# A change to a kernel

A Trainium2 kernel in raw Bass. Each change is traced through the code before it is run; then its result is given, and at the end why.

## The inputs

From the reference program:

~~~python
D_MODEL = 1024
BATCH = 1
SEQ = 256
DEPTH = 2
CONV_DIM = 512
CONV_WIDTH = 3
NSA_HEADS = 8
NSA_GROUPS = 2
HEADS_PER_GROUP = NSA_HEADS // NSA_GROUPS
HEAD_DIM = 64
ROT_DIM = HEAD_DIM // 4
ROPE_THETA = 500000.0
CMP_BLOCK = 32
CMP_STRIDE = 16
CMP_HIDDEN = 256
SLC_BLOCK = 64
N_SELECT = 16
WINDOW = 512
MEM_LEN = 256
MEM_HEADS = 4
MEM_HEAD_DIM = 128
D_FF = 2816
Q_BLOCK = 128
EPS = 1e-6
NEG = -1e30
BIG = 1e30
SPLIT_SIZES = (CONV_DIM, CONV_DIM, CONV_DIM, NSA_HEADS * HEAD_DIM, 6 * NSA_GROUPS * HEAD_DIM, 3 * NSA_HEADS, MEM_HEADS * MEM_HEAD_DIM, 3 * D_MODEL)
MIX_IN = 3 * CONV_DIM + NSA_HEADS * HEAD_DIM + 6 * NSA_GROUPS * HEAD_DIM + 3 * NSA_HEADS + MEM_HEADS * MEM_HEAD_DIM + 3 * D_MODEL
RMS_EPS = 1e-6
SSD_HEAD_DIM = 64
SSD_D_INNER = D_MODEL
SSD_HEADS = SSD_D_INNER // SSD_HEAD_DIM
SSD_GROUPS = 4
SSD_D_STATE = 128
SSD_CONV = 4
SSD_CHUNK = 256
SSD_CONV_DIM = SSD_D_INNER + 2 * SSD_GROUPS * SSD_D_STATE
DIL_HEAD_DIM = 64
DIL_HEADS_PER_GROUP = 8
def setup_inputs(seed=0):
    out = dict(first_inputs(seed))
    for name, value in second_inputs(seed + 1).items():
        if name != "x":
            out[name + "_2"] = value
    return out
def setup_inputs(seed=0):
    import zlib
    import numpy as np
    out = dict(_drawn_inputs(seed))
    spreads = {}
    factors = {'mem_norm': 6.194,
     'cmp_pos_k': 8.0,
     'cmp_k_b1': 31.362,
     'cmp_v_b1': 8.0,
     'even_conv_b_2': 8.0,
     'even_ssd_norm_w_2': 2.826,
     'even_q_norm_2': 8.0,
     'even_k_norm_2': 8.0,
     'odd_norm_w_2': 8.0,
     'odd_q_norm_2': 8.0,
     'odd_k_norm_2': 8.0}
    for name, (base, spread) in spreads.items():
        noise = np.random.default_rng([zlib.crc32(name.encode()), seed]).standard_normal(out[name].shape)
        drawn = base * np.exp(spread * noise) if base else spread * noise
        out[name] = jnp.asarray(drawn.astype(out[name].dtype))
    for name, factor in factors.items():
        out[name] = (out[name] * factor).astype(out[name].dtype)
    return out
~~~

## The kernel

This version passes the check below. Parts that the changes do not touch are left out, as marked.

~~~python
from contextlib import ExitStack
import concourse.bass as bass
import numpy as np
from concourse import mybir
F32 = mybir.dt.float32
F32R = mybir.dt.float32r
I32 = mybir.dt.int32
ALU = mybir.AluOpType
ACT = mybir.ActivationFunctionType
AX = mybir.AxisListType
P = 128
SEQ, NT = 256, 2
# ... lines 13 to 17 left out
HD = 64
# ... lines 19 to 23 left out
SSD_H, DIL_H, MOBA_H = 16, 24, 16
# ... lines 25 to 28 left out
CHUNK, SLOTS = 3072, 4
# ... lines 30 to 43 left out
AT_OUT = AT_BRANCH + BRANCH_CHUNKS
AT_FFN2 = AT_OUT + OUT_CHUNKS
LAYER_CHUNKS = AT_FFN2 + FFN_CHUNKS
EVEN_IN, EVEN_OUT = 22, 4
ODD_B, ODD_A, ODD_OUT = 8, 3, 3
AT_EA = DEPTH * LAYER_CHUNKS
AT_EO = AT_EA + EVEN_IN
AT_OB = AT_EO + EVEN_OUT
AT_OA = AT_OB + ODD_B
AT_OO = AT_OA + ODD_A
CHUNKS = AT_OO + ODD_OUT
LAST_SLOT = (LAYER_CHUNKS - 1) % SLOTS
assert LAYER_CHUNKS % SLOTS == 0 and CHUNKS % SLOTS == 0
UNIT, HIGHS = CHUNK // 3, 6
AHEAD, AHEAD_2 = 2, 3
U_FFN1, U_A, U_B, U_GATE = (3 * at for at in (AT_FFN1, AT_A, AT_B, AT_GATE))
U_BRANCH, U_FFN2 = 3 * AT_BRANCH, 3 * AT_FFN2
U_EVEN, U_OB, U_OA = (3 * at for at in (AT_EA, AT_OB, AT_OA))
U_OUT, U_EO, U_OO = (3 * at for at in (AT_OUT, AT_EO, AT_OO))
N_OUT, N_EO, N_OO = KD, 12, 8
N_BRANCH = 12
N_FFN, N_A, N_B, N_GATE, N_OB, N_OA = 3 * FT, 24, 3, 24, 24, 8
EARLY_GATES = 4
AB_UNITS = [*range(U_A, U_A + N_A), *range(U_B, U_B + N_B)]
GATE_UNITS = [*range(U_GATE, U_GATE + N_GATE)]
BRANCH_UNITS = [*range(U_BRANCH, U_BRANCH + N_BRANCH)]
OUT_UNITS = [*range(U_OUT, U_OUT + N_OUT)]
LAYER_SPLIT = [*range(U_FFN1, U_FFN1 + N_FFN), *AB_UNITS, *GATE_UNITS, *BRANCH_UNITS, *OUT_UNITS,
               *range(U_FFN2, U_FFN2 + N_FFN)]
def even_order():
    def block(c):
        return [("eb", c, j) for j in range(4)]
    def tiles(kind, some):
# ... lines 77 to 85 stand in the diff
TAIL_SPLIT = [*range(U_EVEN, U_EVEN + N_EVEN), *range(U_EO, U_EO + N_EO), *range(U_OB, U_OB + N_OB),
              *range(U_OA, U_OA + N_OA), *range(U_OO, U_OO + N_OO)]
TAIL_OB = N_EVEN + N_EO
EO_ORDER = [8, 9, 10, *range(8), 11]
EO_PARTS = {8: 0, 9: 1, 10: 2, 11: 7}
MERGED_GROUPS = [(0, 4), (4, 6), (6, 8)]
Q_TURNS, K_TURNS = ((0,), (1, 2), (3,), (4, 5)), ((6,), (7, 8), (9,), (10, 11))
assert 3 * LAYER_CHUNKS % HIGHS == 0 and U_B % HIGHS <= HIGHS - N_B
PLACES = 4
def place(u):
    for kind, first, n in (("gate", U_GATE, N_GATE), ("branch", U_BRANCH, N_BRANCH)):
        if first <= u < first + n:
            return kind, (u - first) % PLACES
    if U_OUT <= u < U_OUT + N_OUT:
        return "out", u - U_OUT
    if U_EO <= u < U_EO + N_EO:
        return ("ring", u - U_EO - 4) if 4 <= u - U_EO < 7 else ("even_out", u - U_EO)
    if U_OO <= u < U_OO + N_OO:
        return ("ring", u - U_OO - 2) if u - U_OO >= 4 else ("odd_out", u - U_OO)
    return "ring", u % HIGHS
def held_before(u):
    kind, at = place(u)
    if kind == "out":
        return GATE_UNITS[-1] if at < 3 else BRANCH_UNITS[-1]
    if kind == "even_out":
        return U_EVEN if at < 2 else U_EVEN + N_EVEN - 1
    if kind == "odd_out":
        return U_OB + N_OB - 1
    return None
def occupants(units, before):
    last = {place(u): n for n, u in zip(range(-HIGHS, 0), before)}
    free_at = []
    for n, u in enumerate(units):
# ... lines 119 to 124 left out
LAYER_ROOM = occupants(LAYER_SPLIT, LAYER_SPLIT[-HIGHS:])
TAIL_ROOM = occupants(TAIL_SPLIT, LAYER_SPLIT[-HIGHS:])
BANKS = {"G": 2, "T": 2, "Y": 4}
FIRST_BANK = {"G": 0, "T": 2, "Y": 4}
# ... lines 129 to 135 left out
EVEN_UNITS = [("dil", h, 0) for h in range(8)]
ODD_UNITS = [("moba", p, 0) for p in range(MOBA_H // 2)]
Y_STEPS = (7, 8, 10, 12)
LAG = {"mix": 2, "dil": 2, "moba": 1}
SCORE_BUFFERS = 3
BRANCHES = {"nsa": 2, "mem": 1, "dil": 3, "moba": 2}
# ... lines 142 to 147 left out
class Jobs:
# ... lines 149 to 152 left out
    def add(self, ring, *name):
        at = FIRST_BANK[ring] + self.turn[ring] % BANKS[ring]
        self.turn[ring] += 1
        self.put(at, *name)
    def put(self, bank, *name):
        self.number[name] = (bank, self.count[bank])
        self.count[bank] += 1
# ... lines 160 to 163 left out
    def four(self, name):
        for j in range(4):
            self.add("Y", name, j)
    def attention(self, tag, units):
        lag = LAG[tag]
        for s in range(len(units) + lag + 1):
# ... lines 170 to 178 left out
            if s > lag and units[s - lag - 1][2] == 0:
                self.add("Y", "PV", tag, s - lag - 1)
# ... lines 181 to 185 left out
            self.add("T", "gT", i)
        self.four(("ffn_out", f))
def layer_jobs():
    j = Jobs()
    j.ffn(0)
    for h in range(4):
        j.add("G", "mk", h)
    j.norm("mix")
    for i in range(NT):
        j.add("Y", "mv", i)
    for kind, at in MIX_TILES:
        j.add("G", kind, at)
    for kind, at in ROPED:
        j.add("T", "rot", kind, at)
    for i in range(NT):
        j.add("Y", "tok", i)
    for c in range(2):
        j.add("G", "hid", c)
    for n in range(EARLY_GATES):
        j.add("G", "gate", *divmod(n, 3))
    for name in (("hidT", 0), ("hidT", 1), ("cmp_kv",), ("cmp_S", 0), ("cmp_S", 1), ("cmp_PT",)):
        j.add("T", *name)
    j.attention("mix", MIX_UNITS)
    for m in range(KD):
        for b in range(3):
            j.add("G", "branch", m, b)
    j.four("mixed")
    j.ffn(1)
    assert all(j.turn[r] % BANKS[r] == 0 for r in BANKS), j.turn
    return j
def tail_jobs():
    j = Jobs()
# ... lines 218 to 226 stand in the diff
        j.add("T", "xs", n)
    for n in range(12):
        j.add("T", "qkT", "dil", n)
    for g in range(4):
        j.add("G", "cb", g)
# ... lines 232 to 241 stand in the diff
    for n in range(4):
        j.add("T", "yT", n)
    j.four("even_out")
    j.norm("odd")
    for c in range(6):
        for i in range(NT):
            j.add("Y", "ob", c, i)
    for n in range(8):
        j.add("T", "qkT", "moba", n)
    for s in range(MOBA_H // 2):
        for b in range(2):
            j.add("G", "S", "moba", s, b)
            j.add("T", "PT", "moba", s, b)
        j.put(4 + s % 2, "og", s)
        j.put(6 + s % 2, "PV", "moba", s)
    j.four("odd_out")
    return j
FRONT = Jobs()
FRONT.norm("mem")
LAYER, TAIL = layer_jobs(), tail_jobs()
CONST = {
    "ident": P, "inv": 1, "causal": 384, "dil0": 384, "dil1": 384, "dil2": 384, "reach": 384,
    "cmp_add": 2 * NCMP, "cmp_one": 2 * NCMP, "upto": P, "ones": P, "rotate": P,
    "cos2": 2 * ROT, "sin2": 2 * ROT,
}
PARAM = {
    "g1": KD, "gm": KD, "g2": KD, "gmem": KD, "convw": CF * 3, "posk": 32, "posv": 32,
    "b1k": 2, "b1v": 2, "w2k": 2 * HD, "w2v": 2 * HD,
}
PARAM2 = {
    "ge": KD, "go": KD, "gssd": KD, "cw": 64, "cb": 16, "dtb": SSD_H, "alog": SSD_H, "dskip": SSD_H,
    "qn_dil": HD, "kn_dil": HD, "qn_moba": HD, "kn_moba": HD,
# ... lines 274 to 281 left out
def build(nc, weights, par, par2, const, posts, x_in, mem_in, pos_in, out):
    ctx = ExitStack()
    with ctx:
        def sb(name, shape, dt=F32):
            return ctx.enter_context(nc.sbuf_tensor(name, shape, dt))
        def sem(name):
            return ctx.enter_context(nc.semaphore(name))
# ... lines 289 to 296 left out
        class Job:
            def __init__(self, *name, plus=0):
                part = FRONT if name in FRONT.number else LAYER if name in LAYER.number else TAIL
                self.at, n = part.number[name]
                self.bank = psum[:, self.at, :]
                before = 0 if part is FRONT else lay[0] * LAYER.count[self.at] + FRONT.count[self.at]
                self.round = before + n + plus
                self.full, self.free = full[self.at], free[self.at]
            def wait_empty(self, eng):
                eng.wait_ge(self.free, self.round + 1)
            def wait_full(self, eng):
                eng.wait_ge(self.full, self.round + 1)
            def wait_emptied(self, eng):
                eng.wait_ge(self.free, self.round + 2)
# ... lines 311 to 313 left out
        class Split:
            def __init__(self, u, it=0):
                tail = u >= U_EVEN
                table, room = (TAIL_SPLIT, TAIL_ROOM) if tail else (LAYER_SPLIT, LAYER_ROOM)
                if not tail and u >= 3 * LAYER_CHUNKS:
                    n = len(LAYER_SPLIT) + table.index(u - 3 * LAYER_CHUNKS)
                    free_at = n - HIGHS + 1
# ... lines 321 to 328 left out
                self.room = before + (free_at + HIGHS)
# ... lines 330 to 334 left out
        def high_part(eng, u, it=0):
            unit = Split(u, it)
            eng.wait_ge(w_full[unit.slot], unit.arrived)
            eng.wait_ge(h_room, unit.room)
            eng.activation(unit.high, unit.raw, ACT.Copy).then_inc(h_ready, 1)
        def low_part(eng, u, it=0):
            unit = Split(u, it)
            eng.wait_ge(h_ready, unit.count)
            eng.tensor_tensor(unit.low, unit.raw, unit.high.bitcast(F32), ALU.subtract).then_inc(l_ready, 1)
# ... lines 344 to 430 left out
        V = r2.take(NT, DIL_H * HD)
# ... lines 432 to 437 left out
        Z = gpost
        egT = act[:, :, :, :].rearrange("p a b t -> p (a b) t")
# ... lines 440 to 451 left out
        H_ring = region_r[:, 0:HIGHS * UNIT]
        highs = [H_ring[:, s * UNIT:(s + 1) * UNIT] for s in range(HIGHS)]
# ... lines 454 to 550 left out
        def unit_base(tag):
            return {"mix": lay[0] * len(MIX_UNITS), "dil": DEPTH * len(MIX_UNITS),
                    "moba": DEPTH * len(MIX_UNITS) + len(EVEN_UNITS)}[tag]
        def prob_tiles(kind, s, b):
# ... lines 555 to 557 left out
            elif kind == "dil":
# ... lines 559 to 562 left out
        def scores_of(kind, s):
            n = s % SCORE_BUFFERS
            if kind == "dil":
# ... lines 566 to 575 left out
        def probs_of(kind, s):
            if kind == "mem":
                return [((0, SEQ), 0), ((SEQ, 2 * SEQ), 1)]
            if kind == "dil":
# ... lines 580 to 582 left out
        block = ctx.enter_context(nc.Block())
        @block.sync
# ... lines 585 to 608 left out
        @block.gpsimd
        def _(pool):
# ... lines 611 to 614 left out
            def lows(units):
                for u in units:
                    low_part(pool, u)
            lows(range(U_FFN1, U_FFN1 + AHEAD))
            def body():
                for j, slot in enumerate((0, 1, 0)):
                    norm_low(1 + j + 3 * lay[0])
                    if j == 2:
                        low_part(pool, U_FFN2 + AHEAD_2)
# ... lines 624 to 637 left out
        @block.tensor
        def _(pe):
            lay[0] = 0
            used = []
            def mm(bank, lhsT, rhs, start, stop, signal=None):
# ... lines 643 to 645 left out
                elif used:
                    ins.then_inc(used.pop(0), 1)
            def turn(bank, tile, signal=None):
# ... lines 649 to 651 left out
                elif used:
# ... lines 653 to 884 left out
            def mixer(k):
# ... lines 886 to 926 left out
                ws = [H_ring[:, U_B % HIGHS * UNIT:(U_B % HIGHS + N_B) * UNIT], ring_r[:, AT_B % SLOTS, :]]
# ... lines 928 to 1080 left out
            def heads_turned(tag, some, tiles):
                for n in some:
                    qk, f = divmod(2 * n, tiles)
                    job = Job("qkT", tag, n)
                    job.wait_empty(pe)
                    base = 4 if tag == "moba" else 0
                    pe.wait_ge(qk_ready, base + 2 * qk + 2)
                    for t in range(2):
                        for i in range(NT):
                            turn(job.bank[:, t * SEQ + i * P:t * SEQ + (i + 1) * P],
                                 QK[:, qk, i, (f + t) * P:(f + t + 1) * P], job.full if t and i else None)
# ... lines 1092 to 1101 left out
            def even_unit(*name):
                return U_EVEN + EVEN_AT[name]
            def even_tile(kind, t):
                u = even_unit(kind, t)
                split_feature(Job(kind, t), u)
                if u % 3 == 2 or u == last_even:
                    used.append(w_used[u // 3 % SLOTS])
            def even_block(c, weave=lambda j: None):
                token_block("eb", c, even_unit("eb", c, 0), last_even, weave)
            def first_rows(i, some):
                for kk in some:
                    u = even_unit("eb", 0, kk // 2)
                    unit, job = Split(u), Job("eb", 0, i)
# ... lines 1115 to 1130 left out
            for t in range(0, 5):
                even_tile("xbc", t)
            even_block(1)
            for t in range(5, 10):
                even_tile("xbc", t)
            even_block(2)
            for t in range(10, 16):
                even_tile("xbc", t)
            unit = Split(even_unit("dt"))
            pe.wait_ge(l_ready, unit.count)
            for i in range(NT):
                job = Job("dt", i)
                job.wait_empty(pe)
                for kk in range(KD):
                    products(job.bank[:, 0:SSD_H], [h[:, i, kk, :] for h in (hH, hL)],
                             [w[:, kk * SSD_H:(kk + 1) * SSD_H] for w in (unit.high, unit.low)],
                             kk == 0, kk == KD - 1, job.full if kk == KD - 1 else None)
            unit_used(even_unit("dt"), last_even)
            even_block(3)
            pe.wait_ge(conv_act, 16)
            for n in range(4):
                i, half = n // 2, n % 2
                job = Job("xs", n)
                job.wait_empty(pe)
                for kk in range(4):
                    turn(job.bank[:, kk * P:(kk + 1) * P], xbcT[:, 4 * half + kk, i * P:(i + 1) * P],
                         job.full if kk == 3 else None)
            def state_products(some):
                for g in some:
                    job = Job("cb", g)
                    job.wait_empty(pe)
                    b_, c_ = xbcT[:, 8 + g, :], xbcT[:, 12 + g, :]
                    mm(job.bank[:, 0:SEQ], b_[:, 0:P], c_, True, True)
                    mm(job.bank[:, SEQ:3 * P], b_[:, P:SEQ], c_[:, P:SEQ], True, True, job.full)
            even_block(4)
            state_products((0, 1))
            even_block(5)
# ... lines 1168 to 1175 stand in the diff
            a = dts[:, 7, :].rearrange("p (i h) -> p i h", i=NT)
            mm(job.bank[:, 0:SSD_H], C("upto"), a[:, 0, :], True, True)
            mm(job.bank[:, SSD_H:2 * SSD_H], C("ones"), a[:, 0, :], True, False)
            mm(job.bank[:, SSD_H:2 * SSD_H], C("upto"), a[:, 1, :], False, True, job.full)
            job.wait_emptied(pe)
            acs = dts[:, 2, :].rearrange("p (i h) -> p i h", i=NT)
            job = Job("acsT")
            job.wait_empty(pe)
# ... lines 1184 to 1205 stand in the diff
                    job.wait_empty(pe)
                    for hh in range(2):
                        h = 2 * n + hh
# ... lines 1209 to 1217 stand in the diff
                        h = 2 * (n - 1) + hh
                        e, cols = ebuf[:, (n - 1) % 2, hh, :], slice(h % 8 * HD, (h % 8 + 1) * HD)
                        j0, j1 = outs[h // 8], outs[2 + h // 8]
                        if h % 8 == 0:
                            j0.wait_empty(pe)
                            j1.wait_empty(pe)
                        last = h % 8 == 7
                        mm(j0.bank[:, cols], e[:, 0:P], xdt[:, 0, h * HD:(h + 1) * HD], True, True,
                           j0.full if last else None)
                        mm(j1.bank[:, cols], e[:, P:2 * P], xdt[:, 0, h * HD:(h + 1) * HD], True, False)
                        mm(j1.bank[:, cols], e[:, 2 * P:3 * P], xdt[:, 1, h * HD:(h + 1) * HD], False, True,
                           j1.full if last else None)
            all_emptied(pe, [("qkT", "dil", n) for n in range(12)])
            def head_tile(qk, tile, half):
                return QK[half * HD:(half + 1) * HD, qk, :, tile * P:(tile + 1) * P]
# ... lines 1233 to 1239 stand in the diff
                    job = Job("yT", 2 * i + half)
                    job.wait_empty(pe)
                    for kk in range(4):
                        f = 4 * half + kk
                        turn(job.bank[:, kk * P:(kk + 1) * P], ysb[:, i, f * P:(f + 1) * P],
                             job.full if kk == 3 else None)
            def even_rows(i, some):
                def split_done(n):
                    kk = EO_ORDER[n]
                    pe.wait_ge(eL_ready, EO_PARTS.get(kk, 3 + kk // 4) + 1)
                project_rows("even_out", U_EO, 12, lambda n: (evenH[:, EO_ORDER[n], :], evenL[:, EO_ORDER[n], :]),
                             split_done, i, some)
            states_turned(0)
            even_rows(0, range(3))
            states_turned(1)
            even_rows(0, range(3, 12))
            pe.wait_ge(eL_ready, len(EO_PARTS) + 4)
            even_rows(1, range(12))
            norm("odd", 8)
            normed("odd")
            parted(7)
            def odd_block(c):
                token_block("ob", c, U_OB + 4 * c, None)
            for c in range(5):
                odd_block(c)
            heads_turned("moba", range(4), 8)
            odd_block(5)
            heads_turned("moba", range(4, 8), 8)
            all_emptied(pe, [("qkT", "moba", n) for n in range(8)])
            last = len(ODD_UNITS) - 1
            def odd_rows(i, some):
                project_rows("odd_out", U_OO, 8, lambda kk: (oddH[:, kk, :], oddL[:, kk, :]),
# ... lines 1272 to 1277 left out
            def first_rows(s):
                if s == last + 1:
                    odd_rows(0, range(0, 4))
                elif s == last + 2:
                    odd_rows(0, range(4, 6))
            attention("moba", ODD_UNITS,
                      lambda s, b: odd_qkT[b * HD:(b + 1) * HD, s, :],
                      lambda s, b: odd_qkT[b * HD:(b + 1) * HD, 8 + s, :],
                      lambda s, b: [V[:, n, (2 * s + b) * HD:(2 * s + b + 1) * HD] for n in range(NT)],
# ... lines 1287 to 1290 left out
        @block.scalar
        def _(act_):
# ... lines 1293 to 1296 left out
            def norm(k, source=x, after=None, tiles=range(NT)):
                for i in tiles:
# ... lines 1299 to 1301 left out
                    elif source is x:
# ... lines 1303 to 1320 left out
            def split(first, lo, hi):
                for u in range(first + lo, first + hi):
                    high_part(act_, u)
# ... lines 1324 to 1329 left out
            def ffn(f, k):
# ... lines 1331 to 1333 left out
                split(first, AHEAD_2 + 1 if f else AHEAD, HIGHS)
# ... lines 1335 to 1339 left out
                def body(it):
                    for c in range(SLOTS):
                        silu(c, it)
                        for n in range(3):
                            high_part(act_, first + HIGHS + 3 * c + n, it)
# ... lines 1345 to 1355 left out
            def copy(job, dst, src, func=ACT.Copy, **kw):
                job.wait_full(act_)
                act_.activation(dst, src, func, **kw).then_inc(job.free, 1)
            def attention(tag, units, extra=None):
# ... lines 1360 to 1371 left out
                def evacuate(s, branches):
                    kind = units[s][0]
                    for b in branches:
# ... lines 1375 to 1382 left out
                        copy(job, PTs[:, s % 2, b * 384:b * 384 + n], job.bank[:, 0:n])
# ... lines 1384 to 1393 left out
            def mixer(k):
                def memory_keys(h):
                    job = Job("mk", h)
                    copy(job, mkT[:, h, :], job.bank[:, 0:SEQ])
# ... lines 1398 to 1403 left out
                for u in AB_UNITS[:HIGHS]:
                    high_part(act_, u)
# ... lines 1406 to 1409 left out
                for i in range(NT):
                    job = Job("mv", i)
                    copy(job, mv[:, i, :], job.bank)
                for n, (kind, at) in enumerate(MIX_TILES):
                    if 1 <= n < len(AB_UNITS) - HIGHS + 1:
                        high_part(act_, AB_UNITS[n + HIGHS - 1])
                    job = Job(kind, at)
                    if kind == "u":
                        copy(job, usb[:, at % 2, :], job.bank[:, 0:SEQ])
                    elif (kind, at) in ROPED:
                        copy(job, rope_in[:, ROPED.index((kind, at)), :], job.bank[:, 0:SEQ])
                    elif kind == "qm":
                        copy(job, qmT[:, at, :], job.bank[:, 0:SEQ])
                for i in range(NT):
# ... lines 1424 to 1426 left out
                    copy(job, gate[:, i, :], job.bank[:, 2 * P:2 * P + 24], ACT.Sigmoid)
                Job("cg", CF - 1).wait_emptied(act_)
                for c in range(2):
                    job = Job("hid", c)
                    copy(job, usb[0:2 * NCMP, c, :], job.bank[0:2 * NCMP, 0:256])
                    if c == 0:
                        for u in GATE_UNITS[:3]:
                            high_part(act_, u)
# ... lines 1435 to 1459 left out
                copy(job, vc, job.bank[:, HD:3 * HD].rearrange("p (g d) -> p g d", g=2))
                def gate_copy(n):
                    job = Job("gate", *divmod(n, 3))
                    copy(job, sg[:, n, :], job.bank[:, 0:SEQ], ACT.Sigmoid)
# ... lines 1464 to 1467 left out
                for n in (3, 4):
                    high_part(act_, GATE_UNITS[n])
                act_.wait_ge(cmp_sub, lay[0] + 1)
                act_.activation(cs, cs, ACT.Exp, scale=SCALE).then_inc(cmp_exp, 1)
                for n in (2, 3):
                    high_part(act_, GATE_UNITS[n + 3])
                    gate_copy(n)
                def gates(s):
                    for n in gates_at(s):
                        if n + 3 < N_GATE:
                            high_part(act_, GATE_UNITS[n + 3])
                        gate_copy(n)
                    if s == 1:
                        job = Job("cmp_PT")
                        copy(job, PcT, job.bank.rearrange("p (g t) -> p g t", g=2))
                    if s in Y_STEPS:
                        branch_high(Y_STEPS.index(s))
                    if s >= len(MIX_UNITS):
                        high_part(act_, BRANCH_UNITS[s - len(MIX_UNITS)])
                def branch_high(g):
# ... lines 1488 to 1491 left out
                    elif g == 1:
# ... lines 1493 to 1497 left out
                for n in range(2):
                    branch_high(4 + n)
                    high_part(act_, BRANCH_UNITS[2 + n])
                table(ACT.Sqrt)
                for u in BRANCH_UNITS[PLACES:] + OUT_UNITS[:3]:
                    high_part(act_, u)
# ... lines 1504 to 1510 left out
                for u in OUT_UNITS[3:5]:
                    high_part(act_, u)
                merged_high(2)
                for u in OUT_UNITS[5:]:
                    high_part(act_, u)
# ... lines 1516 to 1526 left out
            act_.activation(small[:, 14:15], eps, ACT.Copy).then_inc(h_room, HIGHS - 1)
# ... lines 1528 to 1538 left out
            def highs_to(n):
                for u in TAIL_SPLIT[highs_done[0]:min(n, N_EVEN)]:
                    high_part(act_, u)
                highs_done[0] = max(highs_done[0], n)
# ... lines 1543 to 1550 left out
            def tiles_convolved(some):
                for t in some:
                    highs_to(EVEN_AT["xbc", t] + HIGHS)
                    job = Job("xbc", t)
                    copy(job, xp[:, t % 2, 3:3 + SEQ], job.bank[:, 0:SEQ])
                    if t >= 1:
                        convolved(t - 1)
            def block_copied(c, turned=((), (), (), ()), root_at=None):
                for j in range(4):
                    if j == root_at:
                        qk_root(1, 0, DIL_H)
                    highs_to(EVEN_AT["eb", c, j] + HIGHS)
                    for n in turned[j]:
                        qk, f = divmod(2 * n, 12)
                        job = Job("qkT", "dil", n)
                        copy(job, QK[:, qk, :, f * P:(f + 2) * P].rearrange("p i (t c) -> p t i c", t=2),
                             job.bank.rearrange("p (t i c) -> p t i c", t=2, i=NT), scale=A2(("qs_dil", "ks_dil")[qk]))
                for i in range(NT):
                    job = Job("eb", c, i)
                    if c < 6:
                        copy(job, QK[:, c // 3, i, c % 3 * 512:(c % 3 + 1) * 512], job.bank)
                    elif c < 9:
                        copy(job, V[:, i, (c - 6) * 512:(c - 5) * 512], job.bank)
                    else:
                        copy(job, Z[:, i, (c - 9) * 512:(c - 8) * 512], job.bank)
            norm_parts("even", [0])
            highs_to(HIGHS - 1)
            norm_parts("even", [1])
            highs_to(HIGHS)
            act_.wait_ge(conv_done, 1)
            act_.wait_ge(gains_ready, 1)
            block_copied(0)
            tiles_convolved(range(0, 5))
            block_copied(1)
            tiles_convolved(range(5, 10))
            block_copied(2)
            tiles_convolved(range(10, 16))
            convolved(15)
            dt3 = dts[:, :, :].rearrange("p k (i h) -> p k i h", i=NT)
            for i in range(NT):
                job = Job("dt", i)
                copy(job, dt3[:, 0, i, :], job.bank[:, 0:SSD_H])
            block_copied(3, root_at=2)
            for n in range(4):
                i, half = n // 2, n % 2
                job = Job("xs", n)
                copy(job, xtok[:, i, half * 512:(half + 1) * 512], job.bank)
            block_copied(4)
            own(act_.activation(neg_a, A2("alog"), ACT.Exp))
            act_.wait_ge(dt_abs, 1)
            act_.activation(dts[:, 2, :], dts[:, 2, :], ACT.Exp, scale=-1.0).then_inc(dt_exp, 1)
            block_copied(5)
# ... lines 1603 to 1628 stand in the diff
            def mixed_high(kk):
                for head in (2 * (kk - 8), 2 * (kk - 8) + 1):
# ... lines 1631 to 1636 stand in the diff
                    act_.wait_ge(y_sq, 1)
                    act_.activation(stat[:, 1, 0:8], stat[:, 0, 0:8], ACT.Sqrt, bias=eps, scale=1.0 / 256)\
                        .then_inc(y_std, 1)
                    high_part(act_, U_EO + 7)
                if s == 9:
                    high_part(act_, U_EO + 8)
                    mixed_high(8)
                    mixed_high(9)
            attention("dil", EVEN_UNITS, even_highs_made)
            mixed_high(10)
            for n in range(4):
                i, half = n // 2, n % 2
                Job("yT", n).wait_emptied(act_)
                some = slice(4 * half, 4 * half + 4)
                act_.activation(evenH[:, some, i * P:(i + 1) * P], even_mixedT[:, some, i * P:(i + 1) * P], ACT.Copy)\
                    .then_inc(eH_ready, 1)
                if n < 3:
                    high_part(act_, U_EO + 9 + n)
            mixed_high(11)
            table(ACT.Sqrt)
            norm(8, after="even_out", tiles=[0])
            split(U_OB, 0, AHEAD)
            norm(8, after="even_out", tiles=[1])
            norm_parts("odd")
            for c in range(6):
                split(U_OB, AHEAD if c == 0 else 4 * c + 4, min(4 * c + 8, N_OB + 4))
                for i in range(NT):
                    job = Job("ob", c, i)
                    dst = QK[:, c // 2, i] if c < 4 else V[:, i, :]
                    copy(job, dst[:, c % 2 * 512:(c % 2 + 1) * 512], job.bank)
                if c in (2, 4):
                    qk_root(2, c // 4, MOBA_H)
                if c >= 4:
                    for n in range(4 * (c - 4), 4 * (c - 4) + 4):
                        job = Job("qkT", "moba", n)
                        copy(job, odd_qkT[:, 2 * n:2 * n + 2, :], job.bank.rearrange("p (t s) -> p t s", t=2),
# ... lines 1673 to 1677 left out
            def out_gates(s):
                if s + 4 < N_OA:
                    high_part(act_, U_OA + s + 4)
                for n in odd_out_at.get(s, ()):
                    high_part(act_, U_OO + n)
                if s >= 4:
                    mixed_high(s - 4)
                if s < N_OA:
                    job = Job("og", s)
                    copy(job, ogT[:, s, :], job.bank[:, 0:SEQ])
# ... lines 1688 to 1695 left out
        @block.vector
        def _(dve):
# ... lines 1698 to 1732 left out
            def split(first, lo, hi):
                for u in range(first + lo, first + hi):
                    low_part(dve, u)
# ... lines 1736 to 1752 left out
            def ffn(f, k, gain):
# ... lines 1754 to 1758 left out
                split(first, ahead, HIGHS)
# ... lines 1760 to 1786 left out
                def lows(c, it):
                    for n in range(3):
                        low_part(dve, first + HIGHS + 3 * c + n, it)
# ... lines 1790 to 1806 left out
            def attention(tag, units, evacuate, extra=None):
                base = unit_base(tag)
                def front(s):
# ... lines 1810 to 1814 left out
                    for b in range(BRANCHES[kind]):
# ... lines 1816 to 1822 left out
                        mask = C(f"dil{b}") if kind == "dil" else C("causal")
                        if kind == "dil":
# ... lines 1825 to 1836 left out
                    if kind == "dil":
# ... lines 1838 to 1875 left out
            def mixer(k, p):
# ... lines 1877 to 1881 left out
                for u in AB_UNITS[:HIGHS]:
                    low_part(dve, u)
# ... lines 1884 to 1899 left out
                for n, (kind, at) in enumerate(MIX_TILES):
                    if 1 <= n < len(AB_UNITS) - HIGHS + 1:
                        low_part(dve, AB_UNITS[n + HIGHS - 1])
# ... lines 1903 to 1915 left out
                    elif kind == "bg":
# ... lines 1917 to 1920 left out
                    elif kind in ("kc", "vc"):
# ... lines 1922 to 2000 left out
                for m in range(KD):
                    for b in range(3):
                        if (m, b) == (6, 1):
                            dve.wait_ge(l_ready, Split(U_OUT).count - 1)
                        if (m, b) in out_lows:
                            low_part(dve, OUT_UNITS[out_lows[m, b]])
# ... lines 2007 to 2022 left out
                for u in OUT_UNITS[3:5]:
                    low_part(dve, u)
                dve.wait_ge(merged, KD * lay[0] + KD)
                merged_low(2)
                for u in OUT_UNITS[5:]:
                    low_part(dve, u)
# ... lines 2029 to 2080 left out
            def lows_to(n):
                for u in TAIL_SPLIT[lows_done[0]:min(n, N_EVEN)]:
                    low_part(dve, u)
                lows_done[0] = max(lows_done[0], n)
# ... lines 2085 to 2089 left out
            lows_to(HIGHS - 1)
# ... lines 2091 to 2097 left out
            for t in range(16):
                lows_to(EVEN_AT["xbc", t] + 4)
# ... lines 2100 to 2164 left out
            def even_copied(qk, i):
                for c in range(3):
                    Job("eb", 3 * qk + c, i).wait_emptied(dve)
# ... lines 2168 to 2196 left out
                dve.tensor_tensor(dt3[:, 7], dt3[:, 6], bc(neg_a, 1, NT), ALU.mult).then_inc(a_ready, 1)
            def states_masked(some):
                for g in some:
                    job = Job("cb", g)
                    job.wait_full(dve)
                    dve.tensor_tensor(cbm[:, g, :], job.bank[:, 0:384], C("reach"), ALU.mult).then_inc(job.free, 1)
            def stepped():
                dt3 = dts[:, :, :].rearrange("p k (i h) -> p k i h", i=NT)
                all_emptied(dve, [("xs", n) for n in range(4)])
                own.settle()
                for i in range(NT):
                    ins = dve.tensor_tensor(xdt[:, i, :].rearrange("p (h d) -> p h d", h=SSD_H),
                                            xtok[:, i, :].rearrange("p (h d) -> p h d", h=SSD_H),
                                            bc(dt3[:, 6, i], 2, HD), ALU.mult)
                    if i:
                        ins.then_inc(xdt_ready, 1)
            def skipped():
                for i in range(NT):
                    own(dve.tensor_tensor(yt[:, i, :].rearrange("p (h d) -> p h d", h=SSD_H),
                                          xtok[:, i, :].rearrange("p (h d) -> p h d", h=SSD_H),
                                          bc(A2("dskip"), 2, HD), ALU.mult))
            EVEN_STEPS = {("squares", 0, 0): 34, ("squares", 0, 1): 36, ("normed", 0, 0): 38, ("normed", 0, 1): 40,
                          ("squares", 1, 0): 48, ("squares", 1, 1): 50, ("normed", 1, 0): 52, ("normed", 1, 1): 55}
            def even_between(*step):
                if step == ("squares", 1, 0):
                    states_masked((2, 3))
                lows_to(EVEN_STEPS[step])
                if step == ("normed", 0, 1):
                    time_steps()
                    states_masked((0, 1))
                    lows_to(42)
                    stepped()
                    lows_to(46)
# ... lines 2230 to 2236 stand in the diff
                cols = slice(half * 512, (half + 1) * 512)
                Job("scan", 2 + half).wait_full(dve)
                for i in range(NT):
                    job = Job("scan", 2 * i + half)
                    job.wait_full(dve)
                    dve.tensor_tensor(ysb[:, i, cols], job.bank, yt[:, i, cols], ALU.add).then_inc(job.free, 1)
            for n in range(9):
                if n >= 1:
# ... lines 2245 to 2250 stand in the diff
                    for hh in range(2):
                        h = 2 * n + hh
                        for i in range(NT):
                            e = ebuf[:, n % 2, hh, 0:SEQ] if i == 0 else ebuf[:, n % 2, hh, SEQ:384]
                            ins = dve.tensor_scalar(e, job.bank[:, hh * SEQ + i * P:(hh + 1) * SEQ],
                                                    acs[:, i * SSD_H + h:i * SSD_H + h + 1], 0.0,
                                                    ALU.subtract, ALU.min)
                            if hh and i:
                                ins.then_inc(job.free, 1)
                            else:
# ... lines 2261 to 2269 stand in the diff
            def even_out(unit, job, rows):
                _, h, _ = unit
                dve.tensor_tensor(even_mixedT[rows, 8 + h // 2, :], job.bank[rows, 0:SEQ], egT[rows, h // 2, :],
                                  ALU.mult).then_inc(job.free, 1)
            y8 = ysb.rearrange("p i (g d) -> p (i g) d", g=4)
            def mixed_low(kk):
                dve.wait_ge(eH_ready, EO_PARTS[kk] + 1)
                dve.tensor_tensor(evenL[:, kk, :], even_mixedT[:, kk, :], evenH[:, kk, :].bitcast(F32), ALU.subtract)\
                    .then_inc(eL_ready, 1)
            def y_steps(s):
                if s == 0:
                    scanned(1)
                elif s in (1, 2):
                    if s == 1:
                        all_emptied(dve, [("scan", j) for j in range(4)])
                    dve.wait_ge(z_ready, 1)
                    own(dve.tensor_tensor(ysb[:, s - 1], ysb[:, s - 1], Z[:, s - 1, :], ALU.mult))
                elif s in (3, 4):
                    own.settle()
                    own(dve.tensor_tensor(yt[:, s - 3], ysb[:, s - 3], ysb[:, s - 3], ALU.mult))
                elif s == 5:
                    own.settle()
                    dve.tensor_reduce(stat[:, 0, 0:8], yt.rearrange("p i (g d) -> p (i g) d", g=4), AX.X, ALU.add)\
                        .then_inc(y_sq, 1)
                elif s == 9:
                    dve.wait_ge(y_std, 1)
                    own(dve.reciprocal(stat[:, 2, 0:8], stat[:, 1, 0:8]))
                elif s == 10:
                    own.settle()
                    dve.tensor_tensor(y8, y8, bc(stat[:, 2, 0:8], 2, 256), ALU.mult).then_inc(y_ready, 1)
                if 6 <= s <= 9:
                    low_part(dve, U_EO + s - 4)
                elif s == 10:
                    mixed_low(8)
                    low_part(dve, U_EO + 6)
                elif s == 11:
                    mixed_low(9)
            attention("dil", EVEN_UNITS, even_out, y_steps)
# ... lines 2308 to 2325 left out
            low_part(dve, U_EO + 7)
            turned_states(2)
            low_part(dve, U_EO + 8)
            turned_states(3)
            states_low(2)
            low_part(dve, U_EO + 9)
            states_low(3)
            low_part(dve, U_EO + 10)
            for head in (6, 7):
                Job("PV", "dil", head).wait_emptied(dve)
            mixed_low(11)
            low_part(dve, U_EO + 11)
# ... lines 2338 to 2354 left out
            def odd_lows(lo, hi):
                for u in TAIL_SPLIT[TAIL_OB + lo:TAIL_OB + hi]:
                    low_part(dve, u)
# ... lines 2358 to 2370 left out
            def gate_lows(s):
                if s + 4 < N_OA:
                    odd_lows(28 + s, 29 + s)
                if 5 <= s <= 8:
                    for n in (2 * s - 10, 2 * s - 9):
                        low_part(dve, U_OO + n)
# ... lines 2377 to 2453 left out
    tiles = [mtile(w, o * CONV + f * P) for f in range(CF) for o in (0, 2, 1)]
# ... lines 2455 to 2474 left out
def tail_chunks(v):
# ... lines 2476 to 2481 left out
    pieces = {("eb", c, j): np.concatenate([w[k * P:(k + 1) * P, a:a + 512] for k in (2 * j, 2 * j + 1)], 1)
              for c, a in enumerate(starts) for j in range(4)}
    pieces.update({("xbc", t): mtile(w, xbc0 + t * P) for t in range(16)})
    pieces.update({("eg", t): mtile(w, g0 + t * P) for t in range(4)})
# ... lines 2486 to 2528 left out
    def tiles(a):
        return np.ascontiguousarray(a[0].reshape(NT, P, D).transpose(1, 0, 2))
# ... lines 2531 to 2550 left out
~~~

## The check

Each version is built for the chip and then run in the instruction-level simulator with its race detector on. The run must end, and the outputs must be finite and agree with the reference within bounds. A version can fail by a data race, a semaphore race, a deadlock, NaN or inf, wrong values, a read of memory that it has not written, or a refusal by the build. The simulator fills memory that was never written with NaN and refuses most reads of bytes that still belong to an earlier tile.

## Change 1, to the kernel above

~~~diff
--- before.py
+++ after.py
@@ -77,9 +77,9 @@
         return [(kind, t) for t in some]
     order = block(0) + tiles("xbc", range(0, 5)) + block(1) + tiles("xbc", range(5, 10)) + block(2)
     order += tiles("xbc", range(10, 16)) + [("dt",)]
-    for c in range(3, 11):
+    for c in (3, 4, 5, 6, 7, 9, 10):
         order += block(c)
-    return order + tiles("eg", range(4))
+    return order + tiles("eg", range(4)) + block(8)
 EVEN_ORDER = even_order()
 EVEN_AT = {name: n for n, name in enumerate(EVEN_ORDER)}
 N_EVEN = len(EVEN_ORDER)
@@ -218,9 +218,10 @@
     j.norm("even")
     for t in range(16):
         j.add("G", "xbc", t)
-    for c in range(10):
+    for c in range(11):
         for i in range(NT):
-            j.add("Y", "eb", c, i)
+            if c != 8:
+                j.add("Y", "eb", c, i)
     for i in range(NT):
         j.add("T", "dt", i)
     for n in range(4):
@@ -232,10 +233,10 @@
     for name in ("acs", "acsT"):
         j.add("T", name)
     j.four("scan")
-    for i in range(NT):
-        j.put(2 + i, "eb", 10, i)
     for t in range(4):
         j.put(2 + t % 2, "eg", t)
+    for i in range(NT):
+        j.put(2 + i, "eb", 8, i)
     for n in range(8):
         j.add("G", "decay", n)
     j.attention("dil", EVEN_UNITS)
@@ -1168,8 +1169,8 @@
             state_products((2, 3))
             even_block(6)
             even_block(7, lambda j: heads_turned("dil", Q_TURNS[j], 12))
-            even_block(8)
-            even_block(9, lambda j: heads_turned("dil", K_TURNS[j], 12))
+            even_block(9)
+            even_block(10, lambda j: heads_turned("dil", K_TURNS[j], 12))
             pe.wait_ge(a_ready, 1)
             job = Job("acs")
             job.wait_empty(pe)
@@ -1184,22 +1185,23 @@
             for i in range(NT):
                 turn(job.bank[0:SSD_H, i * P:(i + 1) * P], acs[:, i, :], job.full if i else None)
             def last_rows(n):
-                u = even_unit("eb", 10, n)
+                u = even_unit("eb", 8, n)
                 unit = Split(u)
                 pe.wait_ge(l_ready, unit.count)
                 for kk in (2 * n, 2 * n + 1):
                     for i in range(NT):
-                        job = Job("eb", 10, i)
+                        job = Job("eb", 8, i)
                         if kk == 0:
                             job.wait_empty(pe)
                         products(job.bank, [h[:, i, kk, :] for h in (hH, hL)],
                                  [w[:, kk % 2 * 512:(kk % 2 + 1) * 512] for w in (unit.high, unit.low)],
                                  kk == 0, kk == KD - 1, job.full if kk == KD - 1 else None)
                 unit_used(u, last_even)
-            last_rows(0)
+            even_tile("eg", 0)
             job.wait_emptied(pe)
             pe.wait_ge(xdt_ready, 1)
             outs = [Job("scan", j) for j in range(4)]
+            ROWS_AT = {4: 0, 5: 1, 7: 2}
             for n in range(9):
                 if n < 8:
                     job = Job("decay", n)
@@ -1209,9 +1211,9 @@
                         mm(job.bank[:, hh * SEQ:(hh + 1) * SEQ], ident[0:SSD_H, h:h + 1].broadcast_to([SSD_H, P]),
                            acsT[0:SSD_H, :], True, True, job.full if hh else None)
                 if n < 3:
-                    last_rows(n + 1)
-                elif 4 <= n < 8:
-                    even_tile("eg", n - 4)
+                    even_tile("eg", n + 1)
+                elif n in ROWS_AT:
+                    last_rows(ROWS_AT[n])
                 if n >= 1:
                     pe.wait_ge(decay_done, n)
                     for hh in range(2):
@@ -1233,7 +1235,8 @@
             attention("dil", EVEN_UNITS,
                       lambda s, b: head_tile(0, 4 * b + s // 2, s % 2),
                       lambda s, b: head_tile(1, 4 * b + s // 2, s % 2),
-                      lambda s, b: [V[:, n, (8 * b + s) * HD:(8 * b + s + 1) * HD] for n in range(NT)])
+                      lambda s, b: [V[:, n, (8 * b + s) * HD:(8 * b + s + 1) * HD] for n in range(NT)],
+                      lambda s: last_rows(3) if s == 0 else None)
             pe.wait_ge(y_ready, 1)
             def states_turned(i):
                 for half in range(2):
@@ -1603,26 +1606,23 @@
             block_copied(6)
             qk_root(1, 1, DIL_H)
             block_copied(7, Q_TURNS)
-            block_copied(8)
-            block_copied(9, K_TURNS)
+            block_copied(9)
+            block_copied(10, K_TURNS)
             job = Job("acs")
             copy(job, dts[:, 2, :], job.bank[:, 0:2 * SSD_H])
             job = Job("acsT")
             copy(job, acsT[0:SSD_H, :], job.bank[0:SSD_H, 0:SEQ])
             for n in range(8):
-                highs_to(EVEN_AT["eb", 10, 0] + n + HIGHS)
-                if n == 3:
-                    for i in range(NT):
-                        job = Job("eb", 10, i)
-                        copy(job, Z[:, i, 512:1024], job.bank)
+                highs_to(EVEN_AT["eg", 0] + n + HIGHS)
+                if n < 4:
+                    job = Job("eg", n)
+                    copy(job, egT[:, n, :], job.bank[:, 0:SEQ])
+                elif n == 6:
+                    for u in (U_EO, U_EO + 1):
+                        high_part(act_, u)
                 act_.wait_ge(decay_in, n + 1)
                 e = ebuf[:, n % 2]
                 act_.activation(e, e, ACT.Exp).then_inc(decay_exp, 1)
-                if n >= 6:
-                    high_part(act_, U_EO + n - 6)
-                if n >= 4:
-                    job = Job("eg", n - 4)
-                    copy(job, egT[:, n - 4, :], job.bank[:, 0:SEQ])
             all_emptied(act_, [("eb", c, i) for c in (9, 10) for i in range(NT)] + [("eg", t) for t in range(4)])
             own(act_.activation(Z[:, :, :], Z[:, :, :], ACT.Silu))
             act_.activation(egT, egT, ACT.Silu).then_inc(z_ready, 1)
@@ -1631,6 +1631,10 @@
                     Job("PV", "dil", head).wait_emptied(act_)
                 act_.activation(evenH[:, kk, :], even_mixedT[:, kk, :], ACT.Copy).then_inc(eH_ready, 1)
             def even_highs_made(s):
+                if s == 0:
+                    for i in range(NT):
+                        job = Job("eb", 8, i)
+                        copy(job, V[:, i, 2 * 512:3 * 512], job.bank)
                 if 1 <= s <= 5:
                     high_part(act_, U_EO + s + 1)
                 if s == 8:
@@ -2230,7 +2234,7 @@
             lows_to(33)
             heads_normed(1, DIL_H, even_copied, (A2("qn_dil"), A2("kn_dil")), even_between)
             skipped()
-            lows_to(EVEN_AT["eb", 10, 0] + 2)
+            lows_to(EVEN_AT["eg", 0] + 2)
             Job("acs").wait_emptied(dve)
             acs = dts[:, 2, :]
             def scanned(half):
@@ -2245,6 +2249,8 @@
                     dve.wait_ge(decay_exp, n)
                     e = ebuf[:, (n - 1) % 2]
                     dve.tensor_tensor(e, e, bc(cbm[:, (n - 1) // 2, :], 1, 2), ALU.mult).then_inc(decay_done, 1)
+                if n >= 7:
+                    low_part(dve, U_EO + n - 7)
                 if n < 8:
                     job = Job("decay", n)
                     job.wait_full(dve)
@@ -2261,9 +2267,7 @@
                                 own(ins)
                     job.wait_emptied(dve)
                     dve.memset(small[:, 52:53], 0.0).then_inc(decay_in, 1)
-                    lows_to(EVEN_AT["eb", 10, 0] + n + 3)
-                    if n >= 6:
-                        low_part(dve, U_EO + n - 6)
+                    lows_to(EVEN_AT["eg", 0] + n + 3)
                 if n == 6:
                     own.settle()
                     scanned(0)
~~~

### Trace

1. Hunks, in order.
- `even_order`: blocks 3-7, 9, 10, then `eg`, then block 8. This sets the order of weight units, hence ring slots and semaphore counts.
- `tail_jobs`: the Y ring now holds `eb` 0-7, 9 and 10. Banks 2/3 get `eg` 0-3 first, then `eb 8`.
- PE: `even_block(9)`, then `even_block(10)` with the K turns. `last_rows` now works on `eb 8`. `eg` 0 comes before the decay loop, `eg` 1-3 at n=0..2, rows 0-2 at n=4, 5, 7, and rows 3 in attention at s=0.
- ACT: blocks 9 and 10 go to `Z`, `eg` copies happen at n<4, the highs of `U_EO` and `U_EO + 1` at n=6, and `eb 8` goes to `V` at s=0.
- DVE: `lows_to` is based on `eg` 0, and the lows of `U_EO` and `U_EO + 1` move to n=7 and n=8.

2. Unit order. Block 0 is 0-3, xbc 4-8, block 1 9-12, xbc 13-17, block 2 18-21, xbc 22-27, dt 28, blocks 3-7 29-48, block 9 49-52, block 10 53-56, eg 57-60, block 8 61-64. `N_EVEN` stays 65 and `EVEN_AT["eg", 0]` is 57, the old value of `EVEN_AT["eb", 10, 0]`. The `EVEN_STEPS` constants therefore address the same positions. `pieces` is keyed by name; the line that packs it is left out.

3. Does PE consume in that order? Block 9, block 10, `eg` 0, then `eg` 1-3 at n=0, 1, 2, rows 0 (61) at n=4, 62 at n=5, 63 at n=7, and 64 in attention at s=0. This equals `TAIL_SPLIT`, so counted `h_room` releases name the right units.

4. PSUM jobs. Y receives 20 `eb` jobs before and after, and PE and ACT both take 9 then 10. Banks 2 and 3 receive six put jobs as before. PE uses eg0 (2), eg1 (3), eg2 (2), eg3 (3), `eb 8,0` (2), `eb 8,1` (3), which is the put order. `j.attention` follows, so PT tiles come later on these banks. The open `eb 8` sums span decays in banks 0/1 and scans in banks 4-7, so no other matmul's start flag reaches their banks.

5. Can the decay loop deadlock? Before it, DVE has run `lows_to(59)`, covering 57 and 58. ACT's `block_copied(10, K_TURNS)` reaches `highs_to(62)`.
- First trip: PE does eg0, decay 0 and eg1. ACT copies eg0 before waiting for `decay_in` 1. DVE drains decay 0, signals, then `lows_to(60)`.
- n=1: ACT makes high 63, whose ring slot was unit 57's (eg0, used). eg2 needs low 59, which is made. DVE `lows_to(61)` provides unit 60.
- n=2: eg3 in bank 3 needs eg1 emptied, at ACT n=1. ACT makes high 64 after unit 58 is used. DVE reaches `lows_to(62)`.
- n=4: rows 0 needs low 61 and eg2/eg3 emptied. ACT copies eg3 at the head of n=3, after exp 2, and neither depends on PE n=4.
- n=7: rows 2 needs low 63, made at DVE n=4 by `lows_to(64)`. Unit 64 is lowered at n=5.
No wait points back to its own result.

6. Are counted highs and lows still in sequence? ACT finishes 0-64 at n=2, then makes `U_EO` and `U_EO + 1` at n=6, then 2-6 at s=1..5. DVE finishes 64 at n=5, `U_EO + n - 7` gives 0 and 1 at n=7 and 8, and `y_steps` continues with 2 at s=6. At DVE n=7 the preceding `dve.wait_ge(decay_exp, n)` is 7, and ACT issued both highs ahead of exp 6; `low_part` also waits on `h_ready`.

7. Weight slots. `U_EO` is in chunk 22 of the tail, reusing chunk 18's slot (units 54-56), released after block 10. Chunk 23 needs 57-59, chunk 24 needs 60-62 (rows 1 at n=5), and chunk 25 needs 63-64, released through `last_even` in `last_rows(3)`. `held_before` makes `U_EO + 2` wait for unit 64. ACT asks for it at s=1, after PE can run 64 at s=0, whose low is already made. Ring places 0-2 were last held by 60, 61 and 62.

8. Late `V` third block. Could PV read `V[..., 1024:1536]` before ACT writes it? The old cover, `all_emptied(pe, [("qkT", "dil", n)...])`, came after block 8's copy on ACT; it no longer does. However, the first two PT tiles take banks 2 and 3 after `eb 8,0` and `eb 8,1` in bank order. PE's empty wait for them requires both `copy(job, V[:, i, 2 * 512:3 * 512], job.bank)` increments. PV of unit 0 needs those transposed probabilities first, so PE itself has waited for both copies.
The copy reads PSUM and writes SBUF on ACT, which is legal. `LAG["dil"]` is 2, and `Jobs.attention` places PV only at `s > lag`, so s=0 comes well before it. The body of PE's attention and where it calls its last argument are left out.

9. `Z` arrives earlier. `block_copied` sends 9 and 10 to columns 0:512 and 512:1024, so both halves are written. The Silu waits on both blocks and on all `eg` jobs. Block 9's last unit, 52, is lowered at the `("normed", 1, 1)` step, so its copy can come right after the K head normalisation, where formerly low 56 came after `skipped()`. Does that normalisation keep scratch in `gpost`? Its body is left out. The printed lines show no such use.

10. `egT` moves to n=0..3. eg0 waits for low 57, which DVE issues after `skipped()`, so head-normalisation work is older. The decay data printed (`ebuf`, `acsT`, `cbm`, `xdt`) is used on both sides of the old write time as well, so the early write meets no new reader among those. `evenH` is written only from ACT s≥8, after unit 64 has let `U_EO + 2` through, so `hH`/`hL` reads by rows 3 precede it. Whether dil score buffers share bytes with `hH`/`hL` is decided in left-out lines.

11. Weighing. Numbering, slots, bank order and the loop's waits all agree. The riskiest new access is PV's read of `V`'s last third, closed by `j.put(2 + i, "eb", 8, i)` standing before the PT jobs on the same banks. The remaining doubt is hidden aliasing of `Z`, and of `hH`/`hL` with the score buffers; a fault there would be a data race. The forecast is a pass.

Verdict before the run: it passes the check (chance of passing: 75 in 100).

### Result

The version passed the check. It also gave the right result on a Trainium2 chip.

## Why change 1 passed

A near version deadlocked:

~~~text
DeadlockException: Deadlock detected!
simulate(): machine quiescent with 6 timeline(s) still parked — deadlock:
  Core 0: PE waits for ACT, ACT waits for PE.
  The program has branches, so an instruction said to be still to come may never run.
  Core 0: PE is stuck at I-7750 (EventSemaphore, just before kernel.py:650): free2 (Sem110) is 57 and must be >= 58. ACT I-11324 (Activation, kernel.py:1361) would add 1, but comes 7 instructions after I-11313, where ACT is stuck; 35 more instructions would add to it.
[cut]
~~~

From that version to this one:

~~~diff
--- before.py
+++ after.py
@@ -1607,6 +1607,6 @@
             qk_root(1, 1, DIL_H)
             block_copied(7, Q_TURNS)
-            block_copied(8)
-            block_copied(9, K_TURNS)
+            block_copied(9)
+            block_copied(10, K_TURNS)
             job = Job("acs")
             copy(job, dts[:, 2, :], job.bank[:, 0:2 * SSD_H])
~~~

Moving block 8 behind the `eg` units could most easily have broken the Activation queue's order of waits. PE now runs `even_block(9)`, `even_block(10)` with the K turns, `acs`, `acsT` and `eg` 0, and reaches `last_rows(0)` for `eb 8` only at n=4. ACT matches this with `block_copied(9)` and `block_copied(10, K_TURNS)`, and copies `eb 8` into `V` at s=0 of attention.

The near version still had `block_copied(8)` and `block_copied(9, K_TURNS)`. Block 8 stands at units 61-64, so its first `highs_to` asks for 61 + 6 = 67, capped at 65. High 64 needs unit 58 (`eg` 1) used, and the copies need `eb 8` full. PE delivers neither before its K turns have been drained, and their copies stood later on ACT.

The message has PE parked on `free2`, 57 against 58, and ACT waiting for PE. The PE wait is likely a K turn on bank 2. ACT's exact wait is not named; a high inside `block_copied(8)` is likely. The correction removes this cycle.

The deciding rule comes from the code: an in-order queue must not wait for work that its partner produces only after a later copy on that queue. ScalarE's strict FIFO is stated by the Trainium skill.

The trace in hindsight. The forecast was right. Step 4 decided it, with "PE and ACT both take 9 then 10", together with step 3's unit order and step 5's loop; the near version differs only in ACT's two `block_copied` calls, and it deadlocks. Recounted: blocks 9, 10, `eg` and 8 at 49, 53, 57 and 61; the highs and lows of the decay loop; six put jobs on banks 2 and 3. Step 10's "ACT s≥8" for the first `evenH` write is loose: `mixed_high(8)` first stands at s=9, which leaves its conclusion standing. Step 8 rested partly on the unprinted bodies of the attention routines, step 9 on the unprinted head normalisation, and step 10 on unprinted buffer layout. The pass settles the aliasing doubts for the simulated run; the right result on the chip is reported separately.

To carry over. When a block of work moves later in one engine's order, walk every partner queue for the old position: a copy or weight split left there can wait for work that the first engine reaches only after a later copy on that same queue.
